# A change to a kernel

A Trainium2 kernel in raw Bass. Each change is traced through the code before it is run; then its result is given, and at the end why.

## The inputs

From the reference program:

~~~python
D_MODEL = 1024
BATCH = 1
SEQ = 512
DEPTH = 1
DEC_BATCH = 8
DEC_SEQ = 1
PAST_LEN = 4096
PAGE_SIZE = 128
MIX_DIM = D_MODEL
CONV_DIM = MIX_DIM // 2
CONV_GROUPS = 8
CONV_WIDTH = 3
RET_DIM = MIX_DIM - CONV_DIM
RET_HEADS = 4
RET_DK = RET_DIM // RET_HEADS
RET_DV = RET_DIM // RET_HEADS
RET_CHUNK = 128
ROPE_BASE = 10000.0
IN_PROJ_DIM = 3 * CONV_DIM + 4 * RET_DIM
N_GROUPS = 4
EXPERTS_PER_GROUP = 8
N_EXPERTS = N_GROUPS * EXPERTS_PER_GROUP
TOP_K_INNER = 2
D_FF_EXPERT = D_MODEL // 2
PLE_DIM = 256
EPS = 1e-6
kernel_name = 'hymba_conv_retention_hmoe_step'
_drawn_inputs = setup_inputs
def setup_inputs(seed: int = 0) -> dict:
    key = jax.random.key(seed)
    ks = jax.random.split(key, 24)
    nrm = jax.random.normal
    f32 = jnp.float32
    D = D_MODEL
    return {
        'x_prompt': nrm(ks[0], (BATCH, SEQ, D), f32),
        'x_sample': nrm(ks[1], (DEC_BATCH, DEC_SEQ, D), f32),
        'state_conv': nrm(ks[2], (DEPTH, DEC_BATCH, CONV_WIDTH - 1, CONV_DIM), f32),
        'state_ret': 0.5 * nrm(ks[3], (DEPTH, DEC_BATCH, RET_HEADS, RET_DK, RET_DV), f32),
        'p_prompt': nrm(ks[4], (DEPTH, BATCH, SEQ, PLE_DIM), f32),
        'p_sample': nrm(ks[5], (DEPTH, DEC_BATCH, DEC_SEQ, PLE_DIM), f32),
        'g_mix': 1.0 + 0.01 * nrm(ks[6], (DEPTH, D), f32),
        'w_in': nrm(ks[7], (DEPTH, D, IN_PROJ_DIM), f32) * D ** -0.5,
        'conv_w': nrm(ks[8], (DEPTH, CONV_WIDTH, CONV_DIM), f32) * CONV_WIDTH ** -0.5,
        'ret_gn': 1.0 + 0.01 * nrm(ks[9], (DEPTH, RET_DIM), f32),
        'w_o': nrm(ks[10], (DEPTH, MIX_DIM, D), f32) * MIX_DIM ** -0.5,
        'g_ffn': 1.0 + 0.01 * nrm(ks[11], (DEPTH, D), f32),
        'w_router_group': nrm(ks[12], (DEPTH, D, N_GROUPS), f32) * D ** -0.5,
        'b_router_group': 0.01 * nrm(ks[13], (DEPTH, N_GROUPS), f32),
        'w_router_expert': nrm(ks[14], (DEPTH, D, N_EXPERTS), f32) * D ** -0.5,
        'b_router_expert': 0.01 * nrm(ks[15], (DEPTH, N_GROUPS, EXPERTS_PER_GROUP), f32),
        'w_gate': nrm(ks[16], (DEPTH, N_EXPERTS, D, D_FF_EXPERT), f32) * D ** -0.5,
        'w_up': nrm(ks[17], (DEPTH, N_EXPERTS, D, D_FF_EXPERT), f32) * D ** -0.5,
        'w_down': nrm(ks[18], (DEPTH, N_EXPERTS, D_FF_EXPERT, D), f32) * D_FF_EXPERT ** -0.5,
        'g_ple': 1.0 + 0.01 * nrm(ks[19], (DEPTH, D), f32),
        'w_ple_proj': nrm(ks[20], (DEPTH, PLE_DIM, D), f32) * PLE_DIM ** -0.5,
        'w_ple_gate': nrm(ks[21], (DEPTH, D, D), f32) * D ** -0.5,
        'g_final': 1.0 + 0.01 * nrm(ks[22], (D,), f32),
    }
def setup_inputs(seed=0):
    import zlib
    import numpy as np
    out = dict(_drawn_inputs(seed))
    spreads = {}
    factors = {'ret_gn': 5.629,
     'g_ffn': 3.086,
     'b_router_group': 7.672,
     'b_router_expert': 4.426,
     'g_ple': 8.0,
     'g_final': 5.586}
    for name, (base, spread) in spreads.items():
        noise = np.random.default_rng([zlib.crc32(name.encode()), seed]).standard_normal(out[name].shape)
        drawn = base * np.exp(spread * noise) if base else spread * noise
        out[name] = __import__('jax').numpy.asarray(drawn.astype(out[name].dtype))
    for name, factor in factors.items():
        out[name] = (out[name] * factor).astype(out[name].dtype)
    return out
~~~

## The kernel

This version passes the check below. Parts that the changes do not touch are left out, as marked.

~~~python
from contextlib import ExitStack
import numpy as np
import concourse.bass as bass
from concourse import mybir
F32 = mybir.dt.float32
F32R = mybir.dt.float32r
F16 = mybir.dt.float16
I32 = mybir.dt.int32
ALU = mybir.AluOpType
ACT = mybir.ActivationFunctionType
AX = mybir.AxisListType
P = 128
D = 1024
KD = D // P
SEQ = 512
NB = 8
T = SEQ + NB
HALF = T // 2
TILES = [(t * P, min(P, T - t * P)) for t in range(5)]
NT = len(TILES)
PAST = 4096
H = 4
CC = 4
WIN_UNITS = 7
NG, EPG = 4, 8
NE = NG * EPG
NR = NG + NE
FF = 512
PLE = 256
EPS = 1e-6
ROWS = 64
OVER = 2 * T // ROWS
NTILE = NE + OVER
NOWHERE = 4096.0
RING = 6
UNIT = 4096
SCALE = float(P) ** -0.5
# ... lines 38 to 64 left out
READERS = dict(buf="D", x="D", q="AD", k="AD", v="A", vt="A", g="A", vb="D", so="D", ot="D", scA="D", scB="D", kt="D", pv="A",
               st="A", mn="DA", vr="AD", gc="A", hc="D", gb="D", co="A", wo="D", xt="A", rt="A", lg="D",
               pt="A", pp="A", rk="D", tot="D", ix="D", u="D", pa="A", pb="A", pg="A")
JOBS = job_list()
CHUNKS = [j for j in JOBS if j[0] in ("q", "k", "v", "g", "gc", "hc", "gb")]
UNIT_OF = dict(q=0, v=1, k=2, g=3, gc=4, hc=5, gb=6)
TAIL_TILES = [NT - 1] + list(range(NT - 1))
TAIL = [("u", 0), ("u", 1), ("pg", 0)]
for _n in range(1, NT):
    TAIL += [("pa", _n)] + ([("u", _n + 1)] if _n + 1 < NT else []) + [("pb", _n)]
GATES = [_job for _job in TAIL if _job[0] != "u"]
def gates(n):
    return sum(_job[1] < n for _job in GATES)
class Plan:
    def __init__(self, jobs):
        self.jobs = jobs
        self.at = {j: n for n, j in enumerate(jobs)}
    def pe(self, job):
        return self.at[job] + 1
    def count(self, engine, n):
        return sum(engine in READERS[k] for k, _ in self.jobs[:n + 1])
    def done(self, engine, job):
        return self.count(engine, self.at[job])
    def free(self, n):
        return (self.jobs[n - 4], READERS[self.jobs[n - 4][0]]) if n >= 4 else (None, "")
HEAD, REST = Plan(JOBS), Plan(TAIL)
WO_HIGH = {("hc", 2): (0,), ("gb", 2): (1,), ("hc", 3): (2, 3)}
HEAD_SLOT = [0, 1, 2, 3, 0, 1, 2, 3, 0]
FIRST_SLOTS, SECOND_SLOTS, PAIR_SLOTS = [4, 5, 1, 2, 3, 0], [None, None, 1, 4, 5, 0], [2, 3, 1, 4, 5, 0]
GATE_SLOTS = PAIR_SLOTS[0:2]
WO_PARTS = ((UNIT // 2, UNIT), (0, UNIT // 2))
WO_ORDER = [0, 4, 1, 2, 3]
def build(nc, a, o):
    y_rows = nc.dram_tensor("y_rows", [2 * T, D], F32, kind="Internal").ap()
    xn_rows = nc.dram_tensor("xn_rows", [T, D], F32, kind="Internal").ap()
# ... lines 100 to 102 left out
    with ExitStack() as ctx:
        def sb(name, shape, dt=F32):
            return ctx.enter_context(nc.sbuf_tensor(name, shape, dt))
        def sem(name):
            return ctx.enter_context(nc.semaphore(name))
        ps = ctx.enter_context(nc.psum_tensor("ps", [P, 8, 512], F32))
        psf = ps[:, :, :].rearrange("p b c -> p (b c)")
        def pair(n):
            return psf[:, (n % 4) * 1024:(n % 4) * 1024 + 1024]
        def halves(ap):
            return ap.rearrange("p (b c) -> p b c", b=2)[:, :, 0:HALF]
# ... lines 114 to 132 left out
        w_r = sb("w_r", [P, KD, NR])
        small = sb("small", [P, 256])
        stats = sb("stats", [P, 48])
        conv_hist = sb("conv_hist", [P, CC, NB, 2])
        new_z = sb("new_z", [P, CC, 10])
# ... lines 138 to 142 left out
        cuts = dict(gmix=8, gffn=8, gple=8, convw=12, gn=4, kdec=16, gam=4, bias=36, desc4=4, desc8=8, thr=8, live=5,
                    valp=10, half=1, nh2=1, eps=1, io48=NTILE)
        at, col = 0, {}
        for name, width in cuts.items():
            col[name] = small[:, at:at + width]
            at += width
        assert at <= 256
        uT = region_u[:, :].rearrange("p (k t) -> p k t", k=KD)
        def at_r(name, n, offset):
            return nc.alloc_sbuf_tensor_at(name, [P, n], F32R, offset=offset)
# ... lines 153 to 199 left out
        def scratch(n, dt=F32):
            words = n if dt == F32 else (n + 1) // 2
            ap = region_m[:, cursor[0]:cursor[0] + words]
            cursor[0] += words
            if dt != F32:
                ap = ap.bitcast(dt)
            return ap
# ... lines 207 to 242 left out
                  (region_m[:, spare_m:spare_m + 512], (2048, 2560)), (region_u[:, 3584:4096], (2560, 3072)),
                  (cos_t[:, 0:512], (3072, 3584)), (sin_t[:, 0:512], (3584, 4096))],
                 [(region_m[:, 0:512], (0, 512)), (region_z[:, 0:2048], (512, 2560)),
                  (region_v[:, 1024:2560], (2560, 4096))]]
        y_buf = [region_v[:, 0:2048], region_m[:, 0:2048]]
        u3T = [region_u[:, i * D:(i + 1) * D] for i in range(2)]
        gate = [region_u[:, 2 * D + i * D:3 * D + i * D] for i in range(2)]
        def gate_low(half, k):
            part, at = (gate_lo[0], k * 512) if half == 0 else (gate_lo_1[k // 4], k % 4 * 512)
            return part[:, at:at + 512]
        slot_filled = [sem(f"slot_filled{i}") for i in range(RING)]
        x_loaded = [sem(f"x_loaded{i}") for i in range(NT)]
        first_chunk = [sem(f"first_chunk{i}") for i in range(4)]
        pp_loaded = sem("pp_loaded")
        rope_loaded = sem("rope_loaded")
        w_hi_ready, w_lo_ready = sem("w_hi_ready"), sem("w_lo_ready")
        u_split = sem("u_split")
        consts_loaded = sem("consts_loaded")
        decay_loaded = sem("decay_loaded")
        state_loaded = [sem(f"state_loaded{i}") for i in range(4)]
        state_scaled = sem("state_scaled")
        state_stored = [sem(f"state_stored{i}") for i in range(4)]
        late_loaded, p_loaded = sem("late_loaded"), sem("p_loaded")
        wo_hi_ready, wo_lo_ready, ret_hi_ready, mix_split = (
            sem("wo_hi_ready"), [sem(f"wo_lo{i}_ready") for i in range(2)], sem("ret_hi_ready"), sem("mix_split"))
        route_loaded = sem("route_loaded")
        xn_stored = [sem(f"xn_stored{i}") for i in range(2)]
        misc_stored = sem("misc_stored")
        root_done = sem("root_done")
        rstd_done = sem("rstd_done")
        xs_done = sem("xs_done")
        act_step = sem("act_step")
        dve_step = sem("dve_step")
        pool_step = sem("pool_step")
        pool_turn, sp_turn = sem("pool_turn"), sem("sp_turn")
# ... lines 278 to 293 left out
        hy_done, hy_root, hy_rstd = sem("hy_done"), sem("hy_root"), sem("hy_rstd")
        gate_hi_ready, gate_lo_ready = sem("gate_hi_ready"), sem("gate_lo_ready")
        u3_ready, u3_hi_ready = sem("u3_ready"), sem("u3_hi_ready")
        pe_tail, act_tail, dve_tail = sem("pe_tail"), sem("act_tail"), sem("dve_tail")
        f_done, f_root, y_done, y_stored = sem("f_done"), sem("f_root"), sem("y_done"), sem("y_stored")
        def head_slot(n):
            return ring[:, HEAD_SLOT[n], :]
        def head_wait(eng, n):
            eng.wait_ge(slot_filled[HEAD_SLOT[n]], 16 * HEAD_SLOT[1:n + 1].count(HEAD_SLOT[n]))
        def chunk_of(n):
            kind, c = CHUNKS[n]
            return head_slot(UNIT_OF[kind])[:, c * D:(c + 1) * D]
        def pair_fill(i, j):
            slots = (FIRST_SLOTS, SECOND_SLOTS)[i] if isinstance(i, int) and i < 2 else PAIR_SLOTS
            slot = slots[j]
            fills = HEAD_SLOT[1:].count(slot) + 1 - int(slots is PAIR_SLOTS and slot in GATE_SLOTS)
            return slot, i * 16 + 16 * fills
        U_O = WIN_UNITS
        OVER_SLOTS = PAIR_SLOTS[2:5]
# ... lines 313 to 315 left out
        def _(sp):
            for t, (r0, m) in enumerate(TILES):
                sp.dma_start(xh[0:m, t, :], a["x"][r0:r0 + m, :]).then_inc(x_loaded[t], 16)
            for c in range(4):
                sp.dma_start(head_slot(0)[:, c * D:(c + 1) * D], a["w_in"][0, :, c * D:(c + 1) * D]).then_inc(
# ... lines 321 to 330 left out
            def load_first(*units):
                for j in units:
                    slot = FIRST_SLOTS[j]
                    sp.dma_start(ring[:, slot, :], a["w_exp"][j]).then_inc(slot_filled[slot], 16)
# ... lines 335 to 357 left out
            def load_pair(i):
                for j in range(6):
                    slot = PAIR_SLOTS[j]
                    if isinstance(i, int) and j < 2:
                        sp.wait_ge(gu_done, 2)
                    else:
                        sp.wait_ge(down_done if j % 3 == 2 else gu_done, i * 2 + (j // 3 - 1))
                    src = a["w_exp"][bass.ds(i * 6 + j, 1)].rearrange("a p c -> (a p) c")
                    sp.dma_start(ring[:, slot, :], src).then_inc(slot_filled[slot], 16)
# ... lines 367 to 402 left out
        def _(pool):
            def load_state(b):
                if b >= 4:
                    pool.wait_ge(state_stored[b % 4], 16 * (b // 4))
                    pool.wait_ge(pe_jobs, HEAD.pe(("so", 0)))
                pool.dma_start(state[b % 4].rearrange("p (h e) -> p h e", h=H), a["state_ret"][b].rearrange(
                    "h d e -> d h e")).then_inc(state_loaded[b % 4], 16)
            def low_half(n):
                pool.wait_ge(w_hi_ready, n + 1)
                if n >= 2:
                    pool.wait_ge(pe_jobs, HEAD.pe(CHUNKS[n - 2]))
                nc.gpsimd.tensor_tensor(w_lo[n % 2], chunk_of(n), w_hi[n % 2], ALU.subtract).then_inc(w_lo_ready, 1)
            gam = col["gam"].unsqueeze(2).to_broadcast([P, H, P])
            def scale_state(b):
                s3 = state[b % 4].rearrange("p (h e) -> p h e", h=H)
                pool.wait_ge(state_loaded[b % 4], 16 * (b // 4 + 1))
                nc.gpsimd.tensor_tensor(s3, s3, gam, ALU.mult).then_inc(state_scaled, 1)
            def store_state(b):
                pool.wait_ge(dve_jobs, HEAD.done("D", ("vb", b)))
                pool.dma_start(o["ret_s"][b].rearrange("h d e -> d h e"),
                               state[b % 4].rearrange("p (h e) -> p h e", h=H)).then_inc(state_stored[b % 4], 16)
            for n in range(len(CHUNKS)):
                low_half(n)
                if n < 4:
                    load_state(n)
                if n == 4:
                    pool.wait_ge(consts_loaded, 16 * 3)
                if 4 <= n < 8:
                    scale_state(n - 4)
                if n == 14:
                    for b in range(4):
                        store_state(b)
                if n == 15:
                    for b in range(4, NB):
                        load_state(b)
                    for b in range(4, NB):
                        scale_state(b)
                if n == 17:
                    for b in range(4, NB):
                        store_state(b)
            for q in range(2):
                at = slice(*WO_PARTS[q])
                pool.wait_ge(wo_hi_ready, 3 + q)
                nc.gpsimd.tensor_tensor(wo_lo[1][:, at], head_slot(U_O + 1)[:, at], wo_hi[1][:, at],
# ... lines 447 to 456 left out
            def store_rows(t):
                r0, m = TILES[t]
                n = WO_ORDER.index(t)
                pool.wait_ge(dve_jobs, HEAD.done("D", ("wo", t)))
                pool.dma_start(xn_rows[r0:r0 + m, :], xn[n % 2][0:m, :]).then_inc(xn_stored[n % 2], 16)
# ... lines 462 to 477 left out
            def copied(ins):
                steps[0] += 1
                ins.then_inc(pool_step, 1)
                pool.wait_ge(pool_step, steps[0])
            def start_gather(b, loaded):
                pool.sem_inc(pool_turn, 1)
                pool.indirect_dma_start(out=xg[b], out_offset=None, in_=xn_half,
                                        in_offset=bass.IndirectOffsetOnAxis(ap=gcol[:, b:b + 1], axis=0),
                                        bounds_check=2 * T - 1, oob_is_err=False).then_inc(loaded, 16)
            def start_scatter(b, stored):
                pool.sem_inc(pool_turn, 1)
                pool.indirect_dma_start(out=y_half, out_offset=bass.IndirectOffsetOnAxis(ap=scol[:, b:b + 1], axis=0),
                                        in_=out_sb[b], in_offset=None,
                                        bounds_check=4 * T - 1, oob_is_err=False).then_inc(stored, 16)
# ... lines 492 to 512 left out
            pair_of_experts(NE // 2 - 1, False)
            base = 2 * NE
            n_over = pool.value_load(over_expert[0:1, OVER:OVER + 1], min_val=0, max_val=OVER)
            with pool.If(n_over > 0):
                pool.wait_ge(out_stored[0], 16 * (NE // 2))
                pool.wait_ge(xg_loaded[0], 16 * (NE // 2))
                with pool.Fori(0, OVER) as q:
                    nc.gpsimd.tensor_copy(gcol[:, 0:1], index[:, bass.ds(q + NE, 1)]).then_inc(pool_step, 1)
                    nc.gpsimd.tensor_copy(scol[:, 0:1], index[:, bass.ds(q + NE + NTILE, 1)]).then_inc(pool_step, 1)
                    pool.wait_ge(pool_step, q * 2 + (base + 2))
                    start_gather(0, ov["xg"])
                    pool.wait_ge(ov["out"], q + 1)
                    start_scatter(0, ov["stored"])
                    pool.wait_ge(ov["stored"], q * 16 + 16)
            with pool.Else():
                pool.wait_ge(index_done, 1)
            for half, dst in enumerate((gate_lo[0][:, 2048:4096], gate_lo_1[1])):
                pool.wait_ge(gate_hi_ready, half * 2 + 2)
                nc.gpsimd.tensor_tensor(dst, ring[:, GATE_SLOTS[half], 2048:4096],
                                        gate_hi[half][:, 2048:4096], ALU.subtract).then_inc(gate_lo_ready, 1)
        @block.scalar
        def _(act):
            act.dma_start(small[:, 0:a["small"].shape[1]], a["small"]).then_inc(consts_loaded, 16)
            act.dma_start(ident[:, :], a["ident"]).then_inc(consts_loaded, 16)
            act.dma_start(buf_rows, a["state_conv"].rearrange("b r c -> (b r) c")).then_inc(consts_loaded, 16)
            steps = [0]
            def link(ins):
                steps[0] += 1
                ins.then_inc(act_step, 1)
                act.wait_ge(act_step, steps[0])
            eps = col["eps"]
            def high_half(n):
                if n < 4:
                    act.wait_ge(first_chunk[n], 16)
                else:
                    head_wait(act, UNIT_OF[CHUNKS[n][0]])
                if n >= 2:
                    act.wait_ge(pe_jobs, HEAD.pe(CHUNKS[n - 2]))
                    act.wait_ge(w_lo_ready, n - 1)
                nc.scalar.activation(w_hi[n % 2], chunk_of(n), ACT.Copy).then_inc(w_hi_ready, 1)
            def ffn_root(c):
                m, turn = TILES[c][1], WO_ORDER.index(c)
                act.wait_ge(h_done, turn + 1)
                if turn >= 2:
                    act.wait_ge(xn_stored[turn % 2], 16 * (turn // 2))
                link(nc.scalar.activation(xn[turn % 2][0:m, :], xh[0:m, c, :], ACT.Square,
                                          accum_out=stats[0:m, 15 + c:16 + c]))
                nc.scalar.activation(stats[0:m, 20 + c:21 + c], stats[0:m, 15 + c:16 + c], ACT.Sqrt,
                                     scale=1.0 / D, bias=eps[0:m, :]).then_inc(ffn_root_done, 1)
            for t, (r0, m) in enumerate(TILES):
                act.wait_ge(x_loaded[t], 16)
                if t == 0:
                    act.wait_ge(dve_step, 1)
                link(nc.scalar.activation(junk[0:m, :], xh[0:m, t, :], ACT.Square, accum_out=stats[0:m, t:t + 1]))
                if t == 0:
                    act.wait_ge(consts_loaded, 16 * 3)
                nc.scalar.activation(stats[0:m, 5 + t:6 + t], stats[0:m, t:t + 1], ACT.Sqrt, scale=1.0 / D,
                                     bias=eps[0:m, :]).then_inc(root_done, 1)
                act.wait_ge(rstd_done, t + 1)
                if t >= 2:
                    act.wait_ge(pe_jobs, HEAD.pe(("x", t - 2)))
                nc.scalar.activation(xs[t % 2][0:m, :], xh[0:m, t, :], ACT.Copy,
                                     scale=stats[0:m, 10 + t:11 + t]).then_inc(xs_done, 1)
                if t == 2:
                    high_half(0)
            act.dma_start(region_d[:, :], a["decay"]).then_inc(decay_loaded, 16)
            act.dma_start(meanw[:, :], a["meanw"]).then_inc(decay_loaded, 16)
            act.dma_start(w_r[:, :, :], a["w_r"]).then_inc(decay_loaded, 16)
            high_half(1)
            done = 0
            for n, (kind, c) in enumerate(JOBS):
                chunk = CHUNKS.index((kind, c)) if (kind, c) in CHUNKS else None
                if chunk is not None and chunk + 2 < len(CHUNKS):
                    high_half(chunk + 2)
                if (kind, c) in WO_HIGH:
                    for q in WO_HIGH[(kind, c)]:
                        half, at = q // 2, slice(*WO_PARTS[q % 2])
                        head_wait(act, U_O + half)
                        act.wait_ge(dve_jobs, HEAD.done("D", ("vr", H - 1)))
# ... lines 592 to 633 left out
                elif kind == "vr":
                    nc.scalar.activation(qk[:, H + c, :].rearrange("p (b c) -> p b c", b=2), halves(b), ACT.Sqrt,
                                         bias=eps).then_inc(act_jobs, 1)
                elif kind == "gc":
                    if c >= 2:
# ... lines 639 to 672 left out
            def evac_rows(b, count, t_done, out_sem):
                act.wait_ge(t_done, count)
                nc.scalar.activation(xgT[b], ps[:, b, :], ACT.Copy).then_inc(out_sem, 1)
            def silu(b, count, g_sem, out_sem):
                act.wait_ge(g_sem, count)
                nc.scalar.activation(sg[b], ps[:, 2 + b, 0:256], ACT.Silu).then_inc(out_sem, 1)
            def evac_out(b, count, d_sem, out_sem):
                act.wait_ge(d_sem, count)
                nc.scalar.activation(out_sb[b], ps[:, 6 + b, :], ACT.Copy).then_inc(out_sem, 1)
            def pair_of_experts(i, first, last):
                for b in range(2):
                    e = i * 2 + b
                    silu(b, e + 1, gu_done, silu_done)
                    if not (last and b == 1):
                        evac_rows(1 - b, e + 2, xt_done, xgT_ready)
                    if not first:
                        act.wait_ge(out_stored[b], i * 16)
                    evac_out(b, e + 1, down_done, out_ready)
            evac_rows(0, 1, xt_done, xgT_ready)
            pair_of_experts(0, True, False)
            with act.Fori(1, NE // 2 - 1) as i:
                pair_of_experts(i, False, False)
            pair_of_experts(NE // 2 - 1, False, True)
            n_over = act.value_load(over_expert[0:1, OVER:OVER + 1], min_val=0, max_val=OVER)
            with act.If(n_over > 0):
                act.wait_ge(out_stored[0], 16 * (NE // 2))
                with act.Fori(0, OVER) as q:
                    evac_rows(0, q + 1, ov["xt"], ov["xgT"])
                    silu(0, q + 1, ov["gu"], ov["silu"])
                    evac_out(0, q + 1, ov["down"], ov["out"])
            with act.Else():
                act.wait_ge(index_done, 1)
            act.wait_ge(out_ready, NE)
            act.wait_ge(down_done, NE)
            for q in range(4):
                half, at = q // 2, slice(q % 2 * 2048, q % 2 * 2048 + 2048)
                act.wait_ge(slot_filled[GATE_SLOTS[half]], pair_fill(NE // 2, half)[1])
                nc.scalar.activation(gate_hi[half][:, at], ring[:, GATE_SLOTS[half], at],
                                     ACT.Copy).then_inc(gate_hi_ready, 1)
            def high_rows(n):
                width = KD * TILES[TAIL_TILES[n]][1]
                act.wait_ge(u3_ready, n + 1)
                if n >= 2:
                    act.wait_ge(pe_tail, REST.pe(GATES[gates(n - 1) - 1]))
                nc.scalar.activation(u3_hi[n % 2][:, 0:width], u3T[n % 2][:, 0:width],
                                     ACT.Copy).then_inc(u3_hi_ready, 1)
            def gate_root(n):
                t = TAIL_TILES[n]
                m = TILES[t][1]
                act.wait_ge(hy_done, n + 1)
                link(nc.scalar.activation(gate[n % 2][0:m, :], xh[0:m, t, :], ACT.Square,
                                          accum_out=stats[0:m, 25 + t:26 + t]))
                nc.scalar.activation(stats[0:m, 30 + t:31 + t], stats[0:m, 25 + t:26 + t], ACT.Sqrt,
                                     scale=1.0 / D, bias=eps[0:m, :]).then_inc(hy_root, 1)
            def final_root(n):
                t = TAIL_TILES[n]
                m = TILES[t][1]
                act.wait_ge(f_done, gates(n + 1))
                link(nc.scalar.activation(gate[n % 2][0:m, :], xh[0:m, t, :], ACT.Square,
                                          accum_out=stats[0:m, t:t + 1]))
                nc.scalar.activation(stats[0:m, 5 + t:6 + t], stats[0:m, t:t + 1], ACT.Sqrt, scale=1.0 / D,
                                     bias=eps[0:m, :]).then_inc(f_root, 1)
            def sigmoid(kind, n):
                t, b, g = TAIL_TILES[n], pair(REST.at[(kind, n)]), gate[n % 2]
                m = TILES[t][1]
                act.wait_ge(pe_tail, REST.pe((kind, n)))
                act.wait_ge(hy_rstd, n + 1)
                if n >= 2 and kind != "pb":
                    act.wait_ge(f_done, gates(n - 1))
                rstd = stats[0:m, 35 + t:36 + t]
                if m == P:
                    at = slice(0, 512) if kind == "pa" else slice(512, D)
                    nc.scalar.activation(g[:, at], b[:, at], ACT.Sigmoid, scale=rstd).then_inc(act_tail, 1)
                else:
                    for c in range(4):
# ... lines 748 to 765 left out
        def _(dve):
            steps = [0]
            def link(ins):
                steps[0] += 1
                ins.then_inc(dve_step, 1)
                dve.wait_ge(dve_step, steps[0])
            V = nc.vector
            link(V.memset(stats[:, :], 1.0))
            def wide(ap, shape):
                return ap.unsqueeze(2).to_broadcast(shape)
            def first_largest(src, top, hot, table, shape):
                link(V.tensor_reduce(top, src, AX.X, ALU.max))
                link(V.tensor_tensor(hot, src, top.to_broadcast(shape), ALU.is_equal))
                link(V.tensor_tensor(hot, hot, table, ALU.mult))
                link(V.tensor_reduce(w1[1], hot, AX.X, ALU.max))
                link(V.tensor_tensor(hot, hot, w1[1].to_broadcast(shape), ALU.is_equal))
            shape4, shape8 = [P, NT, NG], [P, NT, EPG]
            hot_g, hot_1, hot_2, top_g, top_1, top_2 = w4[1], w8[1], w8[2], w1[5], w1[0], w1[2]
# ... lines 784 to 806 left out
            def of_choice(out, table):
                link(V.tensor_tensor(w64, pick, table, ALU.mult))
                link(V.tensor_reduce(out.rearrange("p (k t) -> p k t", k=2).unsqueeze(3), w64, AX.X, ALU.add))
# ... lines 810 to 853 left out
                                ALU.mult).then_inc(hot_done, 1)
            def route_experts(incl):
                link(V.tensor_tensor(ovx, incl[0:1, :].unsqueeze(1).to_broadcast([1, OVER, NE]),
                                     io16[0:1, :].unsqueeze(2).to_broadcast([1, OVER, NE]), ALU.is_le))
                link(V.tensor_reduce(ovc[:, 0:OVER].unsqueeze(2), ovx, AX.X, ALU.add))
                link(V.tensor_scalar(ovc[:, 0:OVER], ovc[:, 0:OVER], float(NE - 1), None, ALU.min))
                link(V.tensor_copy(ovc[:, OVER:OVER + 1], incl[0:1, NE - 1:NE]))
                link(V.tensor_copy(over_expert[:, :], ovc))
            def wo_low_half(q):
                at = slice(*WO_PARTS[q])
                dve.wait_ge(wo_hi_ready, q + 1)
                V.tensor_tensor(wo_lo[0][:, at], head_slot(U_O)[:, at], wo_hi[0][:, at],
                                ALU.subtract).then_inc(wo_lo_ready[0], 1)
            def x_rstd(t):
                m = TILES[t][1]
                dve.wait_ge(root_done, t + 1)
                V.reciprocal(stats[0:m, 10 + t:11 + t], stats[0:m, 5 + t:6 + t]).then_inc(rstd_done, 1)
            dve.wait_ge(consts_loaded, 16 * 3)
            x_rstd(0)
            x_rstd(1)
            done = 0
            for n, (kind, c) in enumerate(JOBS):
                if "D" not in READERS[kind]:
                    continue
                b = pair(n)
                if kind == "lg":
                    dve.wait_ge(pe_jobs, HEAD.pe(("wo", WO_ORDER[-1])))
                    link(V.memset(logit, 0.0))
                    link(V.memset(scan[0][:, 0:16], 0.0))
                    link(V.memset(scan[1][:, 0:16], 0.0))
                    dve.wait_ge(route_loaded, 16 * 4)
                dve.wait_ge(pe_jobs, n + 1)
                if done:
                    dve.wait_ge(dve_jobs, done)
                done += 1
                if kind == "buf":
                    V.tensor_copy(conv_hist[:, :, :, :].rearrange("p c b r -> p c (b r)"),
# ... lines 891 to 1001 left out
                elif kind == "gb":
# ... lines 1003 to 1005 left out
                    if c >= 2:
                        at = slice(0, 3 * T) if c == 2 else slice(3 * T, 4 * T)
                        ks = slice(0, 3) if c == 2 else slice(3, 4)
                        dve.wait_ge(dve_jobs, done)
                        link(V.tensor_copy(mix_few[:, ks, :], mixT[:, ks, SEQ:T]))
# ... lines 1011 to 1015 left out
                elif kind == "wo":
# ... lines 1017 to 1019 left out
                    else:
                        for g in range(4):
                            at = slice(g * 256, (g + 1) * 256)
                            ins = V.tensor_tensor(xh[0:m, c, at], xh[0:m, c, at], b[32 * g:32 * g + m, 0:256],
                                                  ALU.add)
                        ins.then_inc(h_done, 1)
                    dve.wait_ge(ffn_root_done, WO_ORDER.index(c) + 1)
                    link(V.reciprocal(stats[0:m, 10 + c:11 + c], stats[0:m, 20 + c:21 + c]))
                    turn = WO_ORDER.index(c)
                    if turn == 0:
# ... lines 1030 to 1032 left out
                    dve.wait_ge(h_done, turn + 1)
                    V.scalar_tensor_tensor(xn[turn % 2][0:m, :], xh[0:m, c, :], stats[0:m, 10 + c:11 + c],
                                           g_ffn_b[0:m, :], ALU.mult, ALU.mult).then_inc(dve_jobs, 1)
                elif kind == "lg":
                    bias = col["bias"].unsqueeze(1)
                    link(V.tensor_tensor(logit[:, 0:4, :], b[:, 0:4 * NR].rearrange("p (t c) -> p t c", t=4),
                                         wide(stats[:, 10:14], [P, 4, NR]), ALU.mult))
                    link(V.scalar_tensor_tensor(logit[0:NB, 4, :], b[0:NB, 512:512 + NR], stats[0:NB, 14:15],
                                                col["bias"][0:NB, :], ALU.mult, ALU.add))
                    V.tensor_tensor(logit[:, 0:4, :], logit[:, 0:4, :], bias.to_broadcast([P, 4, NR]),
# ... lines 1043 to 1054 left out
                elif kind == "ix":
                    at_x, at_y = slice(0, NTILE), slice(NTILE, 2 * NTILE)
                    V.tensor_copy(ixf[0][:, at_y], b[:, 0:NTILE]).then_inc(dve_jobs, 1)
                    dve.wait_ge(dve_jobs, done)
# ... lines 1059 to 1061 left out
                    link(V.tensor_scalar(ixf[0][:, at_x], index[:, at_y], 2.0, col["half"], ALU.mult, ALU.add))
# ... lines 1063 to 1066 left out
            def mult_up(b, count, s_sem, out_sem):
                dve.wait_ge(s_sem, count)
                V.tensor_tensor(hs[b], sg[b], ps[:, 2 + b, 256:512], ALU.mult).then_inc(out_sem, 1)
            def evac_h(b, count, t_sem, out_sem):
                dve.wait_ge(t_sem, count)
                V.tensor_copy(hT[b], ps[:, 4 + b, 0:256]).then_inc(out_sem, 1)
# ... lines 1073 to 1084 left out
            def combine(n, k):
                t = TAIL_TILES[n]
                m = TILES[t][1]
                yb, h = y_buf[n % 2], xh[0:m, t, :]
                if k == 0:
                    dve.wait_ge(y_loaded[n % 2], 16 * (n // 2 + 1))
                ins = V.scalar_tensor_tensor(h, yb[0:m, k * D:(k + 1) * D], wk[0:m, t, k:k + 1], h, ALU.mult, ALU.add)
                if k:
                    ins.then_inc(hy_done, 1)
                else:
                    link(ins)
# ... lines 1096 to 1117 left out
            def gate_rstd(n):
                t = TAIL_TILES[n]
                m = TILES[t][1]
                dve.wait_ge(hy_root, n + 1)
                V.reciprocal(stats[0:m, 35 + t:36 + t], stats[0:m, 30 + t:31 + t]).then_inc(hy_rstd, 1)
            def gated(kind, n):
                t = TAIL_TILES[n]
                m = TILES[t][1]
                g, x, h = gate[n % 2][0:m, :], pp[0:m, t, :], xh[0:m, t, :]
                at = dict(pa=slice(0, 512), pb=slice(512, D), pg=slice(0, D))[kind]
                dve.wait_ge(act_tail, GATES.index((kind, n)) + 1)
                dve.wait_ge(hy_done, n + 1)
                link(V.tensor_tensor(x[:, at], x[:, at], g[:, at], ALU.mult))
                V.tensor_tensor(h[:, at], h[:, at], x[:, at], ALU.add).then_inc(f_done, 1)
            def final_norm(n):
                t = TAIL_TILES[n]
                m = TILES[t][1]
                h = xh[0:m, t, :]
                dve.wait_ge(f_root, n + 1)
                link(V.reciprocal(stats[0:m, 10 + t:11 + t], stats[0:m, 5 + t:6 + t]))
                dve.wait_ge(f_done, gates(n + 1))
                V.scalar_tensor_tensor(h, h, stats[0:m, 10 + t:11 + t], g_fin_b[0:m, :], ALU.mult,
                                       ALU.mult).then_inc(y_done, 1)
            for half, dst in enumerate((gate_lo[0][:, 0:2048], gate_lo_1[0])):
                dve.wait_ge(gate_hi_ready, half * 2 + 1)
                V.tensor_tensor(dst, ring[:, GATE_SLOTS[half], 0:2048],
                                gate_hi[half][:, 0:2048], ALU.subtract).then_inc(gate_lo_ready, 1)
            combine(0, 0)
            combine(0, 1)
            split_rows(0)
            gate_rstd(0)
            for n in range(NT):
                if n + 1 < NT:
                    split_rows(n + 1)
                gated("pa" if n else "pg", n)
                if n:
                    final_norm(n - 1)
                if n + 1 < NT:
                    gate_rstd(n + 1)
                if n:
                    gated("pb", n)
            final_norm(NT - 1)
        @block.tensor
        def _(pe):
            mm, tr = nc.tensor.matmul, nc.tensor.transpose
            def over_tokens(out, w_of, src, ks, m=P):
                for half in range(2):
                    for k in range(ks):
                        last = mm(halves(out)[0:m, half, :], w_of(k), src(k, half * HALF), start=(k == 0), stop=(k == ks - 1))
                return last
            def over_tokens_split(out, n):
                wh, wl = (x[n % 2].rearrange("p (k c) -> p k c", k=KD) for x in (w_hi, w_lo))
                for half in range(2):
                    if n == 0 and half == 1:
                        pe.wait_ge(u_split, NT)
                    cols = slice(half * HALF, (half + 1) * HALF)
                    for k in range(KD):
                        for s, (w, u) in enumerate(((wh, u_hi), (wh, u_lo), (wl, u_hi))):
                            last = mm(halves(out)[:, half, :], w[:, k, :], u[:, k, cols],
                                      start=(k == 0 and s == 0), stop=(k == KD - 1 and s == 2))
                return last
            def few_rows(out, src, w_of, ks):
                for k in range(ks):
                    for g in range(4):
                        last = mm(out[32 * g:32 * g + NB, 0:256], src(k), w_of(k, g), start=(k == 0),
                                  stop=(k == ks - 1))
                return last
            def u_cols(k, c0):
                return uT[:, k, c0:c0 + HALF]
            pe.wait_ge(consts_loaded, 16 * 3)
            for n, (kind, c) in enumerate(JOBS):
                b = pair(n)
                prev, readers = HEAD.free(n)
                if "A" in readers:
                    pe.wait_ge(act_jobs, HEAD.done("A", prev))
                if prev and prev[0] == "wo":
                    pe.wait_ge(h_done, WO_ORDER.index(prev[1]) + 1)
                elif "D" in readers:
                    pe.wait_ge(dve_jobs, HEAD.done("D", prev))
                def after(engine, job):
                    pe.wait_ge(act_jobs if engine == "A" else dve_jobs, HEAD.done(engine, job))
                if kind == "buf":
                    for k in range(CC):
                        last = tr(b[:, 16 * k:16 * k + 16], buf_rows[:, k * P:(k + 1) * P], ident[0:16, 0:16])
                elif kind == "x":
                    m = TILES[c][1]
                    pe.wait_ge(xs_done, c + 1)
# ... lines 1205 to 1272 left out
                    def mix_hi(k):
                        src, at = (conv_hi, k * T) if k < CC else (ret_hi, (k - CC) * T)
                        return src[:, at + r0:at + r0 + m]
# ... lines 1276 to 1339 left out
            def rows_t(b, in_wait, out_sem):
                pe.wait_ge(*in_wait)
                for k in range(4):
                    last = tr(ps[:, b, k * P:(k + 1) * P], xg[b][:, k * P:(k + 1) * P], ident[:, :])
                last.then_inc(out_sem, 1)
            def in_ring(slot):
                return lambda k: ring[:, slot, k * 512:k * 512 + 512]
            def in_spare(i):
                def rows(k):
                    ap, (c0, _) = next(x for x in spare[i] if x[1][0] <= k * 512 < x[1][1])
                    return ap[:, k * 512 - c0:k * 512 - c0 + 512]
                return rows
            def gate_up(b, units, out_sem):
                xv = xgT[b].rearrange("p (k h r) -> p h k r", h=2, r=ROWS)
                for k in range(KD):
                    for side in range(2):
                        last = mm(ps[side * 64:side * 64 + 64, 2 + b, :], xv[:, k // 4, k % 4, :], units[side](k),
                                  start=(k == 0), stop=(k == KD - 1))
                last.then_inc(out_sem, 1)
            def hidden_t(b, out_sem):
                for k in range(2):
                    last = tr(ps[:, 4 + b, k * P:(k + 1) * P], hs[b][:, k * P:(k + 1) * P], ident[:, :])
                last.then_inc(out_sem, 1)
            def down(b, slot, out_sem):
                w = slot.rearrange("p (k c) -> p k c", k=4)
                for q in range(4):
                    side_in, k = divmod(q, 2)
                    hv = hT[b][:, k * P + side_in * 64:k * P + side_in * 64 + 64]
                    for side in range(2):
                        last = mm(ps[side * 64:side * 64 + 64, 6 + b, :], hv, w[:, q, side * 512:side * 512 + 512],
                                  start=(q == 0), stop=(q == 3))
                last.then_inc(out_sem, 1)
# ... lines 1372 to 1453 left out
def small_constants():
# ... lines 1455 to 1470 left out
    c = dict(
        kdec=kdec.reshape(P, 16), gam=np.tile(np.exp(lg.astype(np.float64)), (P, 1)),
        desc4=np.tile(np.arange(NG, 0, -1), (P, 1)), desc8=np.tile(np.arange(EPG, 0, -1), (P, 1)),
        thr=np.tile(np.arange(1, 9) * ROWS, (P, 1)),
        live=token > 0, valp=valp.reshape(P, 10), half=(np.arange(P) // 64).reshape(P, 1),
        nh2=(np.arange(P) // 64 - 2).reshape(P, 1), eps=np.full((P, 1), EPS), io48=np.tile(np.arange(NTILE), (P, 1)))
    c = {k: x.astype(np.float32) for k, x in c.items()}
    big = dict(
# ... lines 1479 to 1482 left out
        io128=np.tile(np.arange(P) % ROWS, (P, 1)).astype(np.float32),
        io32=np.tile(np.arange(NE), (P, 1)).astype(np.float32),
        io16=np.tile(np.arange(OVER), (P, 1)).astype(np.float32))
    return c, big
def columns(vector):
    return np.ascontiguousarray(vector.reshape(-1, P).T)
def k_major(w, width):
    k, n = w.shape
    return np.ascontiguousarray(w.reshape(k // P, P, n // width, width).transpose(2, 1, 0, 3).reshape(
        n // width, P, (k // P) * width))
def layout(i):
# ... lines 1494 to 1500 left out
    order = ["gmix", "gffn", "gple", "convw", "gn", "kdec", "gam", "bias", "desc4", "desc8", "thr", "live", "valp", "half", "nh2",
             "eps", "io48"]
    arrays["small"] = np.ascontiguousarray(np.concatenate([c[k] for k in order], 1))
    arrays["x"] = np.concatenate([g("x_prompt")[0], g("x_sample")[:, 0]], 0)
    arrays["p"] = np.concatenate([g("p_prompt")[0, 0], g("p_sample")[0, :, 0]], 0)
# ... lines 1506 to 1523 left out
OUTS = dict(y=(T, D), conv_p=(2, 512), ret_p=(H, P, P), conv_s=(NB, 2, 512), ret_s=(NB, H, P, P))
def kernel(**inputs):
# ... lines 1526 to 1529 left out
    ins = {k[3:]: nc.dram_tensor(k, v.shape, mybir.dt.from_np(v.dtype), kind="ExternalInput").ap()
           for k, v in arrays.items()}
    outs = {k: nc.dram_tensor(f"out_{k}", s, F32, kind="ExternalOutput").ap() for k, s in OUTS.items()}
# ... lines 1533 to 1539 left out
~~~

## The check

Each version is built for the chip and then run in the instruction-level simulator with its race detector on. The run must end, and the outputs must be finite and agree with the reference within bounds. A version can fail by a data race, a semaphore race, a deadlock, NaN or inf, wrong values, a read of memory that it has not written, or a refusal by the build. The simulator fills memory that was never written with NaN and refuses most reads of bytes that still belong to an earlier tile. The race detector takes semaphore waits and drains, with what follows from them, as order. Queue order serves between TensorE's matmuls and transposes, except in the row-tile case below; on another engine it does not order a compute instruction's write after an earlier compute instruction's read, whatever the distance. It also counts as data races, when nothing orders them, two engines on one PSUM bank and 32-partition quadrant, reads included; two matmuls from different row tiles of one tiling mode into one bank and quadrant; and two Pool instructions in which different Q7 cores both read or both write the same 16 partitions, the cores being counted from each operand's start partition. A wait on an engine's compute instruction covers its earlier compute instructions. Most reads of SBUF or PSUM bytes last written under another tensor's name are refused, padding included.

## Change 1, to the kernel above

~~~diff
--- before.py
+++ after.py
@@ -257,7 +257,7 @@
         rope_loaded = sem("rope_loaded")
         w_hi_ready, w_lo_ready = sem("w_hi_ready"), sem("w_lo_ready")
         u_split = sem("u_split")
-        consts_loaded = sem("consts_loaded")
+        small_loaded, consts_loaded = sem("small_loaded"), sem("consts_loaded")
         decay_loaded = sem("decay_loaded")
         state_loaded = [sem(f"state_loaded{i}") for i in range(4)]
         state_scaled = sem("state_scaled")
@@ -426,7 +426,7 @@
                 if n < 4:
                     load_state(n)
                 if n == 4:
-                    pool.wait_ge(consts_loaded, 16 * 3)
+                    pool.wait_ge(small_loaded, 16)
                 if 4 <= n < 8:
                     scale_state(n - 4)
                 if n == 14:
@@ -527,12 +527,12 @@
             with pool.Else():
                 pool.wait_ge(index_done, 1)
             for half, dst in enumerate((gate_lo[0][:, 2048:4096], gate_lo_1[1])):
-                pool.wait_ge(gate_hi_ready, half * 2 + 2)
+                pool.wait_ge(gate_hi_ready, half + 3)
                 nc.gpsimd.tensor_tensor(dst, ring[:, GATE_SLOTS[half], 2048:4096],
                                         gate_hi[half][:, 2048:4096], ALU.subtract).then_inc(gate_lo_ready, 1)
         @block.scalar
         def _(act):
-            act.dma_start(small[:, 0:a["small"].shape[1]], a["small"]).then_inc(consts_loaded, 16)
+            act.dma_start(small[:, 0:a["small"].shape[1]], a["small"]).then_inc(small_loaded, 16)
             act.dma_start(ident[:, :], a["ident"]).then_inc(consts_loaded, 16)
             act.dma_start(buf_rows, a["state_conv"].rearrange("b r c -> (b r) c")).then_inc(consts_loaded, 16)
             steps = [0]
@@ -560,12 +560,13 @@
                 nc.scalar.activation(stats[0:m, 20 + c:21 + c], stats[0:m, 15 + c:16 + c], ACT.Sqrt,
                                      scale=1.0 / D, bias=eps[0:m, :]).then_inc(ffn_root_done, 1)
             for t, (r0, m) in enumerate(TILES):
-                act.wait_ge(x_loaded[t], 16)
                 if t == 0:
                     act.wait_ge(dve_step, 1)
+                    link(nc.scalar.activation(stats[:, 40:41], stats[:, 41:42], ACT.Sqrt))
+                act.wait_ge(x_loaded[t], 16)
                 link(nc.scalar.activation(junk[0:m, :], xh[0:m, t, :], ACT.Square, accum_out=stats[0:m, t:t + 1]))
                 if t == 0:
-                    act.wait_ge(consts_loaded, 16 * 3)
+                    act.wait_ge(small_loaded, 16)
                 nc.scalar.activation(stats[0:m, 5 + t:6 + t], stats[0:m, t:t + 1], ACT.Sqrt, scale=1.0 / D,
                                      bias=eps[0:m, :]).then_inc(root_done, 1)
                 act.wait_ge(rstd_done, t + 1)
@@ -705,7 +706,7 @@
             act.wait_ge(out_ready, NE)
             act.wait_ge(down_done, NE)
             for q in range(4):
-                half, at = q // 2, slice(q % 2 * 2048, q % 2 * 2048 + 2048)
+                half, at = q % 2, slice(q // 2 * 2048, q // 2 * 2048 + 2048)
                 act.wait_ge(slot_filled[GATE_SLOTS[half]], pair_fill(NE // 2, half)[1])
                 nc.scalar.activation(gate_hi[half][:, at], ring[:, GATE_SLOTS[half], at],
                                      ACT.Copy).then_inc(gate_hi_ready, 1)
@@ -727,6 +728,8 @@
             def final_root(n):
                 t = TAIL_TILES[n]
                 m = TILES[t][1]
+                if n == NT - 1:
+                    link(nc.scalar.activation(stats[:, 40:41], eps, ACT.Sqrt))
                 act.wait_ge(f_done, gates(n + 1))
                 link(nc.scalar.activation(gate[n % 2][0:m, :], xh[0:m, t, :], ACT.Square,
                                           accum_out=stats[0:m, t:t + 1]))
@@ -868,7 +871,8 @@
                 m = TILES[t][1]
                 dve.wait_ge(root_done, t + 1)
                 V.reciprocal(stats[0:m, 10 + t:11 + t], stats[0:m, 5 + t:6 + t]).then_inc(rstd_done, 1)
-            dve.wait_ge(consts_loaded, 16 * 3)
+            dve.wait_ge(small_loaded, 16)
+            dve.wait_ge(consts_loaded, 16 * 2)
             x_rstd(0)
             x_rstd(1)
             done = 0
@@ -1139,7 +1143,7 @@
                 V.scalar_tensor_tensor(h, h, stats[0:m, 10 + t:11 + t], g_fin_b[0:m, :], ALU.mult,
                                        ALU.mult).then_inc(y_done, 1)
             for half, dst in enumerate((gate_lo[0][:, 0:2048], gate_lo_1[0])):
-                dve.wait_ge(gate_hi_ready, half * 2 + 1)
+                dve.wait_ge(gate_hi_ready, half + 1)
                 V.tensor_tensor(dst, ring[:, GATE_SLOTS[half], 0:2048],
                                 gate_hi[half][:, 0:2048], ALU.subtract).then_inc(gate_lo_ready, 1)
             combine(0, 0)
~~~

### Trace

1. The diff, hunk by hunk.
 - Semaphores: `small_loaded` is new and `consts_loaded` is kept.
 - Pool, chunk 4: the wait moves from `consts_loaded` 48 to `small_loaded` 16.
 - Pool, gate low halves: the wait on `gate_hi_ready` becomes `half + 3`.
 - ACT, first DMA: the load of `small` now increments `small_loaded`.
 - ACT, x loop: a Sqrt from `stats[:, 41:42]` to `stats[:, 40:41]` is added, `x_loaded[t]` is awaited after it, and the wait for constants becomes `small_loaded` 16.
 - ACT, gate high halves: `half` becomes `q % 2` and the column half becomes `q // 2`.
 - ACT, `final_root`: at `n == NT - 1` a Sqrt from `eps` to `stats[:, 40:41]` is added.
 - DVE, start: it waits `small_loaded` 16 and `consts_loaded` 32.
 - DVE, gate low halves: the wait on `gate_hi_ready` becomes `half + 1`.

2. Pool at n == 4. Does anything it reads still depend on the two other constant loads? `scale_state` reads `col["gam"]`, a slice of `small`, and the state, which has its own wait on `state_loaded`. `small` arrives by one DMA, so `small_loaded` at 16 is its full completion count, and by the Trainium skill's page on DMA only the full 16 means that the data has landed. The printed Pool lines read neither `ident` nor `buf_rows`. Closed by `pool.wait_ge(small_loaded, 16)`.

3. Gate halves on ACT. The new order is q=0: half 0, columns 0:2048; q=1: half 1, columns 0:2048; q=2: half 0, columns 2048:4096; q=3: half 1, columns 2048:4096. Each increments `gate_hi_ready` by 1 in one engine's stream, giving 1, 2, 3, 4.
 - DVE half 0 reads `gate_hi[0][:, 0:2048]` and waits 1, written at q=0. Half 1 reads `gate_hi[1][:, 0:2048]` and waits 2, written at q=1. Both match.
 - Pool half 0 reads the upper columns and waits 3, q=2. Half 1 waits 4, q=3. Both match.
 - The slot wait for half 1 now comes at q=1, one trip sooner. All four trips had to see both slots before, and the printed lines make neither fill depend on `gate_hi_ready`.
 - The PE waits of the tail lie in lines 1372 to 1453, which are left out, so nothing is claimed about them.

4. The early Sqrt on ACT. Who writes `stats[:, 41:42]` before it is read? `link(V.memset(stats[:, :], 1.0))` fills all 48 columns, and it is the first DVE link, so `dve_step` reaches 1 at its completion. ACT waits `dve_step` 1 directly before the Sqrt, which orders both the read of column 41 and the write of column 40 after the memset. The input is 1.0, so the result is finite. The printed uses of `stats` stop at column 39. `link` raises the build-time counter and waits, so later numbers stay consistent. The move of `x_loaded[0]` behind it leaves it before the Square that reads `xh`. It closes.

5. The late Sqrt in `final_root`. `eps` is [P, 1] in `small`, loaded long before and awaited by ACT. Its value is 1e-6, so the root is finite. The earlier write of column 40 was linked, hence complete, before this one. Both operands are fp32 in SBUF with 128 partitions, as ScalarE allows. It waits on nothing but its own `act_step`, so it adds no cycle.

6. ACT and DVE starts. ACT needs `eps` for the first Sqrt of a row statistic; `small_loaded` 16 covers it. DVE waits `small_loaded` 16 and `consts_loaded` 32. What increments `consts_loaded` now? The printed increments are
 `act.dma_start(ident[:, :], a["ident"]).then_inc(consts_loaded, 16)` and
 `act.dma_start(buf_rows, ...).then_inc(consts_loaded, 16)`.
 The third, on `small`, went to the other semaphore. The total is 16 + 16 = 32, so the DVE wait for 32 is met.

7. The remaining waiters of `consts_loaded`. Before the change there were four printed ones at `16 * 3`: Pool, ACT, DVE and PE. The diff rewrites the first three. The TensorE block still says, before its job loop,
 `pe.wait_ge(consts_loaded, 16 * 3)`.
 It asks for 48 where the printed increments end at 32. Could another DMA in lines left out supply 16 more? In the earlier version the three loads made exactly 48 and all four engines waited for 48 as "all three have landed". A fourth increment of unrelated timing would have let those waits be met by different increments, which the check refuses, and that version passed. The last hunk of the diff ends in the DVE block, ahead of `@block.tensor`, so no hunk reaches this line or adds an increment.

8. What follows from it. PE stops before its first instruction, so `pe_jobs` stays 0.
 - DVE runs its memset, waits 16 and 32 successfully, runs `x_rstd(0)` and `x_rstd(1)`, then meets its first job with `dve.wait_ge(pe_jobs, n + 1)` and stays there.
 - ACT runs t = 0 and 1. At t = 2 `rstd_done` needs 3, or, if that were given, `pe_jobs` at `HEAD.pe(("x", 0))` is at least 1. Either wait holds it.
 - Pool passes at most its early `low_half` trips; at n = 2 it waits on `pe_jobs` too.
 - No engine printed can raise `consts_loaded` further. All loads that precede the stop finish, and no instruction can then move.

9. Could a different fault come first? The accesses made before the stop include the constant and x loads, the memset, the new Sqrt and the first statistics. Steps 4 and 6 order each. The junk Square at t=0 follows the same `dve_step` wait and its own `x_loaded[0]`. `high_half` for the early chunks keeps its own `first_chunk` wait. No value there is non-finite, no unwritten byte is read, and the new operands are legal for their engine.

10. Weighing. The gate reorder and both added Sqrts are consistent with their waits. The split of the semaphore is not complete: one waiter keeps the old total of 48 against 32 increments available. That holds on every schedule and at the very start of the TensorE stream, ahead of anything in the tail. The forecast is a hang, with TensorE waiting on `consts_loaded` and the other engines waiting behind it.

Verdict before the run: it deadlocks (chance of passing: 2 in 100).

### Result

The version deadlocked.

~~~text
DeadlockException: Deadlock detected!
simulate(): machine quiescent with 42 timeline(s) still parked — deadlock:
  core 0 I-1257: parked on SemWait { wait: SyncWait { sync_type: semaphore, id: 151, ant_name: Some("pe_jobs"), wait_mode: sem_ge_imm, wait_value: Some(1), wait_reg: None }, receive_overhead_ns: 7 }
  core 0 I-2106: parked on SemWait { wait: SyncWait { sync_type: semaphore, id: 121, ant_name: Some("consts_loaded"), wait_mode: sem_ge_imm, wait_value: Some(48), wait_reg: None }, receive_overhead_ns: 29 }
~~~

## Trying a fix

Step 7 found this fault. I-2106, parked on `consts_loaded` for 48, is the TensorE wait `pe.wait_ge(consts_loaded, 16 * 3)`, against 32 printed increments; I-1257, parked on `pe_jobs` for 1, waits behind it. TensorE needs 32, plus `small_loaded` at 16 to keep its old coverage.

~~~diff
--- before.py
+++ after.py
@@ -1189,5 +1189,6 @@
             def u_cols(k, c0):
                 return uT[:, k, c0:c0 + HALF]
-            pe.wait_ge(consts_loaded, 16 * 3)
+            pe.wait_ge(small_loaded, 16)
+            pe.wait_ge(consts_loaded, 16 * 2)
             for n, (kind, c) in enumerate(JOBS):
                 b = pair(n)
~~~

Both counts are exactly what the printed DMAs supply: 16 from the load of `small`, 32 from `ident` and `buf_rows`, so TensorE starts with everything its old wait covered. The risk is what the deadlock hid: a left-out waiter that still asks for 48, a left-out use of `stats` column 40 or 41, or a left-out TensorE wait in the tail that relied on the old order of the gate halves. These look unlikely. Chance of passing: 86 in 100.

The patched version passed the check.

The run confirms that 16 on `small_loaded` and 32 on `consts_loaded` are reached and that the hang is gone; the patched version was not run on a chip. The count of 32 cures the fault. The added wait on `small_loaded` is more order than the printed TensorE reads need. The left-out risks in the forecast were guesses, and none showed.

## Why change 1 failed

The deciding rule is arithmetic in the code: a wait may not exceed what the remaining increments add up to. Before the change the load of `small` supplied the third 16, so the old total was met in every block.

A chip would hang too (not run): the Trainium skill's page on debugging hangs lists an unsatisfiable semaphore wait as a usual cause.

The trace in hindsight. Steps 6 and 7 decided it, and both hold.

Step 8 is false on Pool: "at n = 2 it waits on `pe_jobs` too". `low_half(0)` first waits for `w_hi_ready` 1, and ACT issues `high_half(0)` only after its t = 2 wait for `rstd_done` 3, where it is held. Pool parks at n = 0.

Step 3 is false in "All four trips had to see both slots before": q = 0 and 1 awaited only half 0's slot, q = 2 and 3 only half 1's.

Step 7 inferred that no left-out line supplies a further 16; the message bears that out. The tail waits of TensorE, open in step 3, lie in left-out lines; the patched version passes with the gate reorder and both added Sqrts kept.

To carry over. When one of several DMAs is moved off a shared semaphore, list every wait on that semaphore in every engine's block and compare each with the sum of the increments that remain.
